# A change to a kernel

A Trainium2 kernel in raw Bass. Each change is traced through the code before it is run; then its result is given, and at the end why.

## The inputs

From the reference program:

~~~python
D_MODEL = 1024
BATCH = 1
SEQ = 128
DEPTH = 1
DEC_BATCH = 1
DEC_SEQ = 512
PAST_LEN = 128
GRID_W = 64
HEAD_DIM = 64
N_HEADS = 12
N_KV_HEADS = 4
GQA_GROUP = N_HEADS // N_KV_HEADS
ATTN_DIM = N_HEADS * HEAD_DIM
KV_DIM = N_KV_HEADS * HEAD_DIM
F_GROUPS = 4
F_HD = 64
F_DIM = F_GROUPS * F_HD
MIX_DIM = F_DIM + ATTN_DIM
IN_DIM = F_DIM + ATTN_DIM + 2 * KV_DIM
WINDOW = 128
Q_BLOCK = 128
ROPE_THETA = 10000.0
N_EXPERTS = 64
TOP_K = 8
N_EXPERT_GROUPS = 8
TOPK_GROUPS = 4
EXPERT_DIM = 256
SHARED_DIM = 256
ROUTED_SCALE = 2.5
MOE_BLOCK = 128
EPS = 1e-6
kernel_name = 'hybrid_fourier_swa_moe_diffusion_step'
_drawn_inputs = setup_inputs
def setup_inputs(seed: int = 0) -> dict:
    key = jax.random.key(seed)
    ks = jax.random.split(key, 24)
    f32 = jnp.float32
    def nrm(k, shape, scale):
        return jax.random.normal(k, shape, f32) * scale
    D = D_MODEL
    return {
        'x_prompt': nrm(ks[0], (BATCH, SEQ, D), 1.0),
        'x_sample': nrm(ks[1], (DEC_BATCH, DEC_SEQ, D), 1.0),
        'cache_k': nrm(ks[2], (DEC_BATCH, DEPTH, PAST_LEN, N_KV_HEADS, HEAD_DIM), 1.0),
        'cache_v': nrm(ks[3], (DEC_BATCH, DEPTH, PAST_LEN, N_KV_HEADS, HEAD_DIM), 1.0),
        'c': nrm(ks[4], (DEC_BATCH, D), 1.0),
        'c_ctx': nrm(ks[5], (D,), 1.0),
        'w_mod': nrm(ks[6], (DEPTH, D, 6 * D), 0.5 * D ** -0.5),
        'b_mod': nrm(ks[7], (DEPTH, 6 * D), 0.02),
        'norm1': 1.0 + nrm(ks[8], (DEPTH, D), 0.05),
        'w_in': nrm(ks[9], (DEPTH, D, IN_DIM), D ** -0.5),
        'w_fourier': nrm(ks[10], (DEPTH, F_GROUPS, F_HD, F_HD), F_HD ** -0.5),
        'sink': nrm(ks[11], (DEPTH, N_HEADS), 0.5),
        'w_out': nrm(ks[12], (DEPTH, MIX_DIM, D), MIX_DIM ** -0.5),
        'norm2': 1.0 + nrm(ks[13], (DEPTH, D), 0.05),
        'w_router': nrm(ks[14], (DEPTH, D, N_EXPERTS), D ** -0.5),
        'router_bias': nrm(ks[15], (DEPTH, N_EXPERTS), 0.01),
        'w_gate': nrm(ks[16], (DEPTH, N_EXPERTS, D, EXPERT_DIM), D ** -0.5),
        'w_up': nrm(ks[17], (DEPTH, N_EXPERTS, D, EXPERT_DIM), D ** -0.5),
        'w_down': nrm(ks[18], (DEPTH, N_EXPERTS, EXPERT_DIM, D), EXPERT_DIM ** -0.5),
        'ws_gate': nrm(ks[19], (DEPTH, D, SHARED_DIM), D ** -0.5),
        'ws_up': nrm(ks[20], (DEPTH, D, SHARED_DIM), D ** -0.5),
        'ws_down': nrm(ks[21], (DEPTH, SHARED_DIM, D), SHARED_DIM ** -0.5),
        'norm_f': 1.0 + nrm(ks[22], (D,), 0.05),
    }
def setup_inputs(seed=0):
    import zlib
    import numpy as np
    out = dict(_drawn_inputs(seed))
    spreads = {}
    factors = {'sink': 8.0}
    for name, (base, spread) in spreads.items():
        noise = np.random.default_rng([zlib.crc32(name.encode()), seed]).standard_normal(out[name].shape)
        drawn = base * np.exp(spread * noise) if base else spread * noise
        out[name] = __import__('jax').numpy.asarray(drawn.astype(out[name].dtype))
    for name, factor in factors.items():
        out[name] = (out[name] * factor).astype(out[name].dtype)
    return out
~~~

## The kernel

This version passes the check below. Parts that the changes do not touch are left out, as marked.

~~~python
from contextlib import ExitStack
import numpy as np
import concourse.bass as bass
from concourse import mybir
F32 = mybir.dt.float32
BF16 = mybir.dt.bfloat16
I32 = mybir.dt.int32
U32 = mybir.dt.uint32
ALU = mybir.AluOpType
ACT = mybir.ActivationFunctionType
AX = mybir.AxisListType.X
P = 128
D = 1024
KD = D // P
LAT = 4
T = 1 + LAT
NTOK = T * P
# ... lines 18 to 22 left out
E = 64
# ... lines 24 to 29 left out
R = 32
# ... lines 31 to 47 left out
TILES = tuple((n, u) for n, r in enumerate(ORDER) for u in range(UNITS[r]))
NQ = len(TILES) // 4
LAST = tuple((FIRST[n] + UNITS[r] - 1) // 4 for n, r in enumerate(ORDER))
XGROUPS = 14
XBLK = 4 * XGROUPS
NT = NQ + XBLK
SLOTS = 5
RBUF = 12
# ... lines 56 to 65 stand in the diff
    keep = np.zeros((P, C_N), np.float32)
    keep[:, C_ID:C_ID + P] = np.eye(P)
# ... lines 68 to 75 left out
    keep[:, C_COL] = a
    keep[:E, C_COL + 1] = key
# ... lines 78 to 83 stand in the diff
            tiles[ORDER[TILES[4 * b + j][0]], j, b] = 1.0
# ... lines 85 to 114 left out
def build(nc, x_prompt, x_sample, cache_k, cache_v, c, c_ctx, w_mod, b_mod, norm1, w_in, w_fourier, sink,
# ... lines 116 to 118 left out
    with ctx:
        def sb(name, shape, dt=F32):
# ... lines 121 to 127 stand in the diff
        xs = sb("xs", [P, T, D])
        reg_h = sb("reg_h", [P, 5120])
        reg_p = sb("reg_p", [P, 7680])
        reg_b = sb("reg_b", [P, 6144])
        reg_y = sb("reg_y", [P, 2560])
        def view(reg, off, *dims):
            n = int(np.prod(dims))
            v = reg[:, off:off + n]
            if len(dims) == 2:
                v = v.rearrange("p (a b) -> p a b", a=dims[0])
            if len(dims) == 3:
                v = v.rearrange("p (a b c) -> p a b c", a=dims[0], b=dims[1])
            return v
# ... lines 141 to 170 left out
        m_cs = view(reg_b, 4864, 2, 2, P)
        g1bc = view(ring, slot(0) + 4096, 2, D)
# ... lines 173 to 178 stand in the diff
        def halves(reg, off, n):
# ... lines 180 to 185 left out
        h2row = view(reg_y, 0, 2, D)
        b_oh = [halves(reg, off, 2 * TOPK * NT).rearrange("p (k v b) -> p k v b", k=TOPK, v=2)
                for reg, off in ((reg_h, 4224), (reg_y, 0))]
# ... lines 189 to 195 stand in the diff
        gm = view(reg_p, 6656, T, E)
        gate_s = view(reg_p, 6976, NQ + 1)
        gate_x = reg_p[:, 6976 + NQ:6976 + NQ + 1]
# ... lines 199 to 205 stand in the diff
        h_t = view(reg_y, 2048, 2, 2 * P)
        keep = sb("keep", [P, C_N])
        ident, ones, iota = keep[:, C_ID:C_ID + P], keep[:, C_ONE:C_ONE + P], keep[:, C_IOTA:C_IOTA + P]
# ... lines 209 to 248 left out
        ecol = view(reg_b, 3904, NT)
        pick = view(reg_b, 4224, 2, E)
# ... lines 251 to 266 left out
        shift = view(reg_b, 4832, E)
# ... lines 268 to 275 stand in the diff
        s_x = sem("tokens_in")
# ... lines 277 to 296 left out
        s_a2 = sem("a2_steps")
# ... lines 298 to 337 left out
        s_x2 = sem("outproj_read")
# ... lines 339 to 345 stand in the diff
        s_r = sem("logits_done")
        s_re = sem("logit_exp_ready")
        s_gm = sem("gates_ready")
        s_gmo = sem("gates_out")
        s_mm = sem("expert_mask_ready")
        s_rt = sem("routing_products_done")
# ... lines 352 to 362 left out
        s_tab = sem("tables_ready")
# ... lines 364 to 368 left out
        s_she = sem("shared_h_t_ready")
        s_shd = sem("shared_down_done")
        s_shm = sem("shared_gated")
        s_shx = sem("shared_added")
# ... lines 373 to 381 stand in the diff
        s_ht = sem("block_h_transposed")
        s_he = sem("block_h_t_ready")
        s_y = sem("block_down_done")
        s_ya = sem("block_y_by_act")
        s_yb = sem("block_y_by_dve")
        s_yo = [sem(f"scattered{i}") for i in range(2)]
        s_gc = sem("block_gates_ready")
        s_rowl = sem("last_token_row_in")
        s_du = sem("second_rows_summed_by_dve")
        s_zero = sem("zero_rows_out")
        s_kept = sem("kept_block_tokens_ready")
        s_epe = sem("extra_block_steps_by_pe")
        s_eact = sem("extra_block_steps_by_act")
        s_edve = sem("extra_block_steps_by_dve")
# ... lines 396 to 413 left out
        homes = (view(ring, slot(3), SLOT), view(ring, slot(0), SLOT), view(ring, slot(1), SLOT), view(reg_p, 0, SLOT),
                 view(ring, slot(2), SLOT))
# ... lines 416 to 419 left out
        def at_least(eng, s, value):
            if not isinstance(value, int) or value > 0:
                eng.wait_ge(s, value)
        def w_gu(home):
            return home[:, 0:4096].rearrange("p (w k f) -> p k w f", w=2, k=KD)
        def w_dn(home):
            return home[:, 4096:SLOT].rearrange("p (k n) -> p k n", k=2)
        n_even, n_odd = (NQ + 1) // 2, NQ // 2
# ... lines 428 to 452 left out
        KEPT = NQ - 2
        def scattered(b):
# ... lines 455 to 462 stand in the diff
        wmod_v = w_mod[0].rearrange("(p k) n -> p k n", p=P)
# ... lines 464 to 467 left out
        def _(sp):
# ... lines 469 to 524 left out
            def load_down(n, e):
                sp.dma_start(homes[n % SLOTS][:, 4096:SLOT], rows_of(wd_v, e)).then_inc(s_dn[n % SLOTS], 16)
# ... lines 527 to 529 left out
            sp.dma_start(ring[:, o + 4096:o + SLOT], ws_down[0].rearrange("(p k) n -> p (k n)", p=P)).then_inc(s_ring[SHARED], 16)
# ... lines 531 to 536 stand in the diff
# ... lines 537 to 542 left out
# ... lines 543 to 549 stand in the diff
                sp.wait_ge(s_g, LAST[n - SLOTS] + 1)
                load_gate_up(n, e[n])
            def next_down(n):
                sp.wait_ge(s_y, LAST[n - SLOTS] + 1)
# ... lines 554 to 565 left out
            groups = sp.value_load(trip[0:1, 0:1], min_val=0, max_val=XGROUPS)
            with sp.If(groups > 0):
                with sp.Fori(0, XGROUPS) as i:
                    with sp.If(i < groups):
# ... lines 570 to 576 stand in the diff
            sp.wait_ge(s_y, KEPT)
            sp.wait_ge(s_yo[0], 16 * (n_even - 1))
            sp.wait_ge(s_yo[1], groups * 64 + 16 * (n_odd - 1))
            sp.wait_ge(s_zero, 32)
# ... lines 581 to 599 left out
        def _(pool):
# ... lines 601 to 622 left out
            for cond in range(2):
                pool.tensor_tensor(a2bc[:, cond, :], a2bc[:, cond, :], n2bc, ALU.mult).then_inc(s_a2, 1)
# ... lines 625 to 717 stand in the diff
# ... lines 718 to 721 left out
            act.dma_start(keep[:], keep_c).then_inc(s_small, 16)
# ... lines 723 to 857 left out
            def shared_silu(t):
# ... lines 859 to 863 left out
                act.copy(up[:, t % 2, :], bank[2 + t % 2][:, F:2 * F])
# ... lines 865 to 875 stand in the diff
                act.copy(h2t[:, t, 0:4, :], bank[4][:, :].rearrange("p (a b) -> p a b", a=4)).then_inc(s_t2a, 1)
            logit_exp(T - 1)
            act.dma_start(nfbc, norm_f.rearrange("(a n) -> a n", a=1).to_broadcast([P, D])).then_inc(s_nf, 16)
            def shared_h_t(t):
                act.wait_ge(s_sht, t + 1)
                if t >= 2:
                    act.wait_ge(s_shd, t - 1)
                act.copy(h_t[:, t % 2, :], bank[4][:, 0:2 * P]).then_inc(s_she, 1)
# ... lines 884 to 890 stand in the diff
# ... lines 891 to 906 left out
# ... lines 907 to 928 stand in the diff
                act.activation(sg[:, p, :], bank[2 + p][:, 0:F], ACT.Silu).then_inc(s_sg, 1)
# ... lines 930 to 952 stand in the diff
            groups = act.value_load(trip[0:1, 0:1], min_val=0, max_val=XGROUPS)
            with act.If(groups > 0):
# ... lines 955 to 974 stand in the diff
            for t in range(T):
                act.wait_ge(s_x3, t + 1)
                act.activation(squared, xs[:, t, :], ACT.Square,
                               accum_out=ssq[:, 2 * T + t:2 * T + t + 1]).then_inc(s_ssq, 1)
# ... lines 979 to 982 left out
        def _(dve):
# ... lines 984 to 1183 left out
            for t in range(T):
# ... lines 1185 to 1205 left out
                if t == T - 1:
                    dve.wait_ge(s_h2a, T)
                    dve.tensor_tensor(h2row[:, t % 2, :], h2row[:, t % 2, :], sh2bc[:, cond, :], ALU.add).then_inc(s_h2, 1)
# ... lines 1209 to 1212 left out
            route(T - 2)
# ... lines 1214 to 1220 stand in the diff
# ... lines 1221 to 1224 left out
            dve.wait_ge(s_rt, 2)
# ... lines 1226 to 1229 left out
            link(dve.scalar_tensor_tensor(by_rank[0:E, 2, :], rank, scal[0:E, 0:1], iota[0:E, 0:E], ALU.is_equal, ALU.mult))
            dve.tensor_reduce(rank_e, by_rank[0:E, 2, :], AX, ALU.add).then_inc(s_ecol, 1)
# ... lines 1232 to 1237 stand in the diff
            link(dve.tensor_scalar(xb[:], over_i[:], 0.0, None, ALU.max))
            link(dve.tensor_tensor_scan(xinc[:], ones[:, 0:E], xb[:], float(NQ), ALU.mult, ALU.add))
# ... lines 1240 to 1249 left out
            link(dve.tensor_scalar(code_i, code.rearrange(flat), -BIG, None, ALU.add))
            link(dve.tensor_single_scalar(part_i, code_i, P - 1, ALU.bitwise_and))
# ... lines 1252 to 1259 stand in the diff
                    dve.wait_ge(s_tb, t - 1)
                    dve.wait_ge(s_oh, t - 1)
                    dve.wait_ge(s_ohr, t - 1)
                with nc.allow_low_precision("zeros, ones and tokens under 128 are exact"):
                    dve.tensor_tensor(hit, iota[:, 0:NT].unsqueeze(1).to_broadcast([P, TOPK, NT]),
                                      block_f[:, t, :].unsqueeze(2).to_broadcast([P, TOPK, NT]), ALU.is_equal).then_inc(s_hit, 1)
                    dve.wait_ge(s_hit, t + 1)
                    dve.tensor_scalar(blocks[:, :, 1, :], hit, scal[:, 0:1], None, ALU.mult)
                    dve.tensor_tensor(place, iota.unsqueeze(1).to_broadcast([P, TOPK, P]),
                                      place_f[:, t, :].unsqueeze(2).to_broadcast([P, TOPK, P]), ALU.is_equal).then_inc(s_oh, 1)
            link(dve.tensor_scalar(x_cmp, xinc, scal[:, 4:5], None, ALU.is_le))
            dve.tensor_reduce(x_e, x_cmp, AX, ALU.add).then_inc(s_ecol, 1)
            dve.wait_ge(s_tb, T)
            link(dve.tensor_copy(row_p, bank[6][:, NT:2 * NT]))
# ... lines 1274 to 1280 stand in the diff
            dve.tensor_copy(trip[:], tripn[:])
            dve.wait_ge(s_rt, 5)
# ... lines 1283 to 1288 stand in the diff
                dve.wait_ge(s_shd, t + 1)
                at_least(dve, s_shx, t)
                for hf in range(2):
                    cols = slice(512 * hf, 512 * hf + 512)
                    last = dve.tensor_tensor(sh_tmp[:, cols], bank[SHARED_BANKS[t][hf]][:, :], g2bc[:, min(t, 1), cols], ALU.mult)
# ... lines 1294 to 1306 stand in the diff
                dve.wait_ge(s_gc, cb + 1)
# ... lines 1308 to 1316 stand in the diff
            def gated(b, p):
                dve.wait_ge(s_sg, b + 1)
                at_least(dve, s_ht, b - 1)
                dve.tensor_tensor(hh[:, p, :], sg[:, p, :], bank[2 + p][:, F:2 * F], ALU.mult).then_inc(s_h, 1)
            def y_out(b):
                y_half(b, b % 2, scattered(b), gate_s[:, b:b + 1], y_banks(b)[1])
            def kept_tokens():
# ... lines 1324 to 1329 left out
                for i in range(2):
                    for t in range(T):
# ... lines 1332 to 1355 stand in the diff
            with dve.If(groups > 0):
                with dve.Fori(0, XGROUPS) as i:
# ... lines 1358 to 1372 stand in the diff
            dve.wait_ge(s_nf, 16)
# ... lines 1374 to 1379 left out
            def first_rows(t):
                rows = token_rows(4 * t)
# ... lines 1382 to 1436 left out
        def _(pe):
# ... lines 1438 to 1713 left out
            def gate_up(home, out, x_of, ks=range(KD)):
                w = w_gu(home)
                for k in ks:
                    last = pe.matmul(bank[out][:, :], x_of(k), w[:, k], start=(k == 0), stop=(k == KD - 1))
                return last
            def h_transposes(src):
                v = src.rearrange("p (q j) -> p j q", j=2)
                for j in range(2):
                    last = pe.transpose(bank[4][:, j * P:(j + 1) * P], v[:, j, :], ident)
                return last
# ... lines 1724 to 1730 left out
            def shared_h_t(t):
                pe.wait_ge(s_shh, t + 1)
                at_least(pe, s_she, t)
                h_transposes(sg_up[t]).then_inc(s_sht, 1)
            def shared_down(t):
# ... lines 1736 to 1744 stand in the diff
# ... lines 1745 to 1812 left out
# ... lines 1813 to 1845 stand in the diff
                p = b % 2
                tiles = [n for n, u in TILES[4 * b:4 * b + 4]]
# ... lines 1848 to 1856 stand in the diff
                for hf in range(2):
                    for i in range(2):
                        for j, n in enumerate(tiles):
# ... lines 1860 to 1936 stand in the diff
            pe.wait_ge(s_yb, KEPT + 1)
# ... lines 1938 to 1977 left out
~~~

## The check

Each version is built for the chip and then run in the instruction-level simulator with its race detector on. The run must end, and the outputs must be finite and agree with the reference within bounds. A version can fail by a data race, a semaphore race, a deadlock, NaN or inf, wrong values, a read of memory that it has not written, or a refusal by the build. The simulator fills memory that was never written with NaN and refuses most reads of bytes that still belong to an earlier tile. The race detector takes semaphore waits and drains, with what follows from them, as order. Queue order serves between TensorE's matmuls and transposes, except in the row-tile case below; on another engine it does not order a compute instruction's write after an earlier compute instruction's read, whatever the distance. It also counts as data races, when nothing orders them, two engines on one PSUM bank and 32-partition quadrant, reads included; two matmuls from different row tiles of one tiling mode into one bank and quadrant; and two Pool instructions in which different Q7 cores both read or both write the same 16 partitions, the cores being counted from each operand's start partition. A wait on an engine's compute instruction covers its earlier compute instructions. Most reads of SBUF or PSUM bytes last written under another tensor's name are refused, padding included.

## Change 1, to the kernel above

~~~diff
--- before.py
+++ after.py
@@ -56,10 +56,9 @@
 NROW = NTOK * TOPK
 SLOT = 6144
 LATER = 2 * KD
-ROW = D + E
 BIG = 65536.0
 HIT = 1e30
-C_ID, C_ONE, C_IOTA, C_VT, C_KEY, C_PERM, C_COL, C_N = 0, 128, 256, 384, 392, 456, 520, 525
+C_ID, C_ONE, C_IOTA, C_VT, C_KEY, C_PERM, C_COL, C_N = 0, 128, 256, 384, 392, 456, 520, 526
 D_ROPE, D_DFT, D_C64, D_S64, D_U, D_ML, D_MR, D_N = 0, 512, 768, 896, 1024, 1152, 1280, 1408
 def shape_constants():
     a = np.arange(P)
@@ -78,6 +77,7 @@
     keep[list(ORDER), C_COL + 2] = R * np.array(FIRST)
     keep[list(ORDER), C_COL + 3] = -R * (np.array(FIRST) + np.array([UNITS[r] for r in ORDER]))
     keep[:, C_COL + 4] = a + NQ
+    keep[:, C_COL + 5] = a // R
     tiles = np.zeros((E, 4, NQ), np.float32)
     for b in range(NQ):
         for j in range(4):
@@ -121,7 +121,9 @@
             return ctx.enter_context(nc.sbuf_tensor(name, shape, dt))
         def sem(name):
             return ctx.enter_context(nc.semaphore(name))
-        h2_dram = nc.dram_tensor("h2_rows", (NTOK, ROW), F32, kind="Internal").ap()
+        h2_dram = nc.dram_tensor("h2_rows", (NTOK, D), F32, kind="Internal").ap()
+        h2_quarters = h2_dram.rearrange("t (g q) -> (t g) q", g=4)
+        gates_dram = nc.dram_tensor("gate_rows", (NTOK, E), F32, kind="Internal").ap()
         y_dram = nc.dram_tensor("expert_rows", (NROW, D), F32, kind="Internal").ap()
         mod_dram = nc.dram_tensor("mod_rows", (6, 2, D), F32, kind="Internal").ap()
         ring = sb("ring", [P, 4 * SLOT])
@@ -173,6 +175,7 @@
         a2bc = view(ring, slot(1) + 4096, 2, D)
         sh2bc = view(reg_b, 2048, 2, D)
         n2bc = view(reg_b, 4096, D)
+        h2perm = view(reg_b, 4096, D)
         g2bc = view(reg_b, 0, 2, D)
         nfbc = view(reg_b, 2048, D)
         h2t = view(reg_p, 0, T, KD * P).rearrange("p t (k q) -> p t k q", k=KD)
@@ -189,7 +192,8 @@
         hits = [halves(reg, off, TOPK * NT).rearrange("p (k b) -> p k b", k=TOPK) for reg, off in ((reg_h, 3200), (reg_y, 1024))]
         row_p = view(reg_h, 3712, NT)
         tile_i = view(reg_h, 3840, NT).bitcast(U32)
-        xg = view(reg_h, 0, 2, ROW)
+        xq = view(reg_h, 0, 2, D)
+        xgate = view(reg_h, 2 * D, 2, E)
         xg_t = view(reg_h, 2176, 2, KD * P)
         hh = view(reg_h, 4224, 2, F)
         sg = view(reg_p, 6144, 2, F)
@@ -199,7 +203,8 @@
         yb = view(reg_y, 0, 2, D)
         token_hit = (view(reg_b, 5120, T, P), view(reg_b, 3072, T, P))
         token_at = view(reg_b, 4944, 2, T)
-        xt_x = xg[:, 0, 0:D]
+        xt_x = xq[:, 0, :]
+        quarter_at = view(reg_p, 7168, 4, NT).bitcast(U32)
         zeros = view(reg_b, 5120, D)
         gated_sum = view(reg_h, 0, D)
         squared = view(reg_h, D, D)
@@ -268,8 +273,9 @@
         x_cmp = view(reg_b, 4608, E)
         row_i = sb("row_i", [P, NT], U32)
         tok_i = sb("tok_i", [P, NT], U32)
-        tokc = sb("tokc", [P, 2], U32)
-        rowc = sb("rowc", [P, 2], U32)
+        tok_f = sb("tok_f", [P, NT])
+        tokc = sb("tokc", [P, 5], U32)
+        rowc = sb("rowc", [P, 1], U32)
         bank = [ctx.enter_context(nc.psum_tensor(f"bank{i}", [P, 512], F32)) for i in range(8)]
         s_c = sem("conditions_in")
         s_small = sem("small_inputs_in")
@@ -339,7 +345,8 @@
         s_x2r = sem("x2_ready")
         s_h2a = sem("h2_rows_scaled")
         s_h2 = sem("h2_rows_ready")
-        s_h2o = [sem(f"h2_rows_out{i}") for i in range(2)]
+        s_h2p = sem("h2_rows_in_quarters")
+        s_h2o = sem("h2_rows_out")
         s_t2 = sem("h2_transposed")
         s_t2a = sem("h2t_by_act")
         s_t2b = sem("h2t_by_dve")
@@ -373,9 +380,9 @@
         s_xg = [sem(f"gathered{i}") for i in range(2)]
         s_idx = sem("pool_index_copied")
         s_pool = sem("pool_wait_passed")
-        s_xt = sem("block_transposed")
-        s_xa = sem("block_t_by_act")
-        s_xb = sem("block_t_by_dve")
+        s_tokf = sem("row_tokens_ready")
+        s_rep = sem("row_tokens_spread")
+        s_xb = sem("block_rows_transposed")
         s_g = sem("block_gate_up_done")
         s_sg = sem("block_silu_ready")
         s_h = sem("block_h_ready")
@@ -455,8 +462,6 @@
             return 16 * (b // 2)
         def y_banks(b):
             return (0, 1) if b == KEPT else (5, 6)
-        def xt_banks(b):
-            return (5, 6) if b >= 2 and b % 2 == 0 and b < KEPT else (0, 1)
         wg_v = w_gate.rearrange("l e (p k) f -> (l e) p (k f)", p=P)
         wu_v = w_up.rearrange("l e (p k) f -> (l e) p (k f)", p=P)
         wd_v = w_down.rearrange("l e (p k) n -> (l e) p (k n)", p=P)
@@ -531,6 +536,9 @@
             sp.wait_ge(s_mta, 2 * T)
             for cond in range(2):
                 broadcast(g2bc[:, cond, :], mod_dram[5, cond:cond + 1, :], s_g2)
+            for t in range(T):
+                sp.wait_ge(s_h2p, t + 1)
+                sp.dma_start(h2_dram[t * P:(t + 1) * P, :], h2perm).then_inc(s_h2o, 16)
             sp.wait_ge(s_op, 2 * T)
             sp.wait_ge(s_x2, 2 * T)
             sp.wait_ge(s_h2a, T)
@@ -543,7 +551,7 @@
             load_gate_up(3, e[3])
             sp.wait_ge(s_shg, T)
             load_down(3, e[3])
-            sp.wait_ge(s_xg[0], 16)
+            sp.wait_ge(s_xg[0], 80)
             load_gate_up(4, e[4])
             def next_gate_up(n):
                 e[n] = sp.value_load(eid[0:1, n:n + 1], min_val=0, max_val=E - 1)
@@ -570,7 +578,7 @@
                         for j in range(4):
                             x = sp.value_load(eid[0:1, bass.ds(i * 4 + E + j, 1)], min_val=0, max_val=E - 1)
                             sp.wait_ge(s_y, KEPT)
-                            sp.wait_ge(s_epe, i * 16 + 4 * j + 1)
+                            sp.wait_ge(s_epe, i * 12 + 3 * j + 1)
                             sp.dma_start(homes[4][:, 0:2048], rows_of(wg_v, x)).then_inc(s_xw, 16)
                             sp.dma_start(homes[4][:, 2048:4096], rows_of(wu_v, x)).then_inc(s_xw, 16)
                             sp.dma_start(homes[4][:, 4096:SLOT], rows_of(wd_v, x)).then_inc(s_xw, 16)
@@ -625,93 +633,87 @@
             for cond in range(2):
                 pool.wait_ge(s_a2, cond + 1)
                 pool.tensor_tensor(a2bc[:, cond, :], a2bc[:, cond, :], n2bc, ALU.add).then_inc(s_a2, 1)
+            pool.wait_ge(s_a2, 4)
+            def quarters_first(t):
+                pool.wait_ge(s_h2, t + 1)
+                at_least(pool, s_h2o, 16 * t)
+                pool.tensor_copy(h2perm.rearrange("p (g k i) -> p g k i", g=4, k=KD),
+                                 h2row[:, t % 2, :].rearrange("p (g i k) -> p g k i", g=4, k=KD)).then_inc(s_h2p, 1)
             for t in range(T - 1):
                 pool.wait_ge(s_x2, 2 * t + 2)
                 pool.tensor_tensor(xs[:, t, :], xs[:, t, :], x2_tmp, ALU.add).then_inc(s_x2r, 1)
                 pool.wait_ge(s_h2a, t + 1)
                 pool.tensor_tensor(h2row[:, t % 2, :], h2row[:, t % 2, :], sh2bc[:, min(t, 1), :], ALU.add)\
                     .then_inc(s_h2, 1)
+                quarters_first(t)
+            quarters_first(T - 1)
             for t in range(T):
                 pool.wait_ge(s_shs, t + 1)
                 pool.tensor_tensor(sg_up[t], sg_up[t], up[:, t % 2, :], ALU.mult).then_inc(s_shh, 1)
-            pool.wait_ge(s_tab, 1)
-            for b in range(2):
-                pool.tensor_copy(tokc[:, b:b + 1], tok_i[:, b:b + 1]).then_inc(s_idx, 1)
-            pool.wait_ge(s_h2o[0], 48)
-            pool.wait_ge(s_h2o[1], 32)
+            pool.wait_ge(s_tab, 2)
+            pool.wait_ge(s_h2o, 16 * T)
             pool.wait_ge(s_gmo, 16)
-            def gather(p):
-                pool.indirect_dma_start(out=xg[:, p, :], out_offset=None, in_=h2_dram,
-                                        in_offset=bass.IndirectOffsetOnAxis(ap=tokc[:, p:p + 1], axis=0),
+            def gather(p, quarters, tokens):
+                for j in range(4):
+                    pool.indirect_dma_start(out=xq[:, p, 2 * P * j:2 * P * (j + 1)], out_offset=None, in_=h2_quarters,
+                                            in_offset=bass.IndirectOffsetOnAxis(ap=quarters(j), axis=0),
+                                            bounds_check=4 * NTOK - 1, oob_is_err=False).then_inc(s_xg[p], 16)
+                pool.indirect_dma_start(out=xgate[:, p, :], out_offset=None, in_=gates_dram,
+                                        in_offset=bass.IndirectOffsetOnAxis(ap=tokens, axis=0),
                                         bounds_check=NTOK - 1, oob_is_err=False).then_inc(s_xg[p], 16)
-            def scatter(cb, p, copied, earlier, by_act=None, by_dve=None):
-                at_least(pool, s_yo[p], earlier)
-                pool.sem_inc(s_pool, 1)
-                pool.tensor_copy(rowc[:, p:p + 1], row_i[:, bass.ds(cb, 1)]).then_inc(s_idx, 1)
-                pool.wait_ge(*(by_act or (s_ya, cb + 1)))
-                pool.wait_ge(*(by_dve or (s_yb, cb + 1)))
-                pool.wait_ge(s_idx, copied)
-                pool.sem_inc(s_pool, 1)
-                pool.indirect_dma_start(out=y_dram, out_offset=bass.IndirectOffsetOnAxis(ap=rowc[:, p:p + 1], axis=0),
+            def next_gather(b):
+                if b < NQ:
+                    if b >= 2:
+                        pool.wait_ge(s_xb, b - 1)
+                        pool.wait_ge(s_gc, b - 1)
+                    gather(b % 2, lambda j: quarter_at[:, j, b:b + 1], tok_i[:, b:b + 1])
+            def scatter(p, rows):
+                pool.indirect_dma_start(out=y_dram, out_offset=bass.IndirectOffsetOnAxis(ap=rows, axis=0),
                                         in_=yb[:, p, :], in_offset=None,
                                         bounds_check=NROW - 1, oob_is_err=False).then_inc(s_yo[p], 16)
-            COPIES = 2 * NQ + 1
-            pool.wait_ge(s_idx, 2)
-            gather(0)
-            gather(1)
-            copies = [2]
-            def next_gather(b):
-                if b < NQ:
-                    pool.wait_ge(s_xt, b - 1)
-                    pool.wait_ge(s_gc, b - 1)
-                    pool.tensor_copy(tokc[:, b % 2:b % 2 + 1], tok_i[:, b:b + 1]).then_inc(s_idx, 1)
-                    copies[0] += 1
-                    pool.wait_ge(s_idx, copies[0])
-                    gather(b % 2)
             def next_scatter(b):
-                copies[0] += 1
-                scatter(b, b % 2, copies[0], scattered(b))
-            next_gather(2)
-            next_gather(3)
+                pool.wait_ge(s_ya, b + 1)
+                pool.wait_ge(s_yb, b + 1)
+                scatter(b % 2, row_i[:, b:b + 1])
+            for b in range(3):
+                next_gather(b)
             pool.wait_ge(s_sht, T)
             pool.memset(zeros, 0.0).then_inc(s_idx, 1)
+            pool.wait_ge(s_idx, 1)
             for b in (KEPT, KEPT + 1):
-                pool.tensor_copy(rowc[:, b % 2:b % 2 + 1], row_i[:, b:b + 1]).then_inc(s_idx, 1)
-            copies[0] += 3
-            pool.wait_ge(s_idx, copies[0])
-            for p in range(2):
-                pool.indirect_dma_start(out=y_dram, out_offset=bass.IndirectOffsetOnAxis(ap=rowc[:, p:p + 1], axis=0),
+                pool.indirect_dma_start(out=y_dram, out_offset=bass.IndirectOffsetOnAxis(ap=row_i[:, b:b + 1], axis=0),
                                         in_=zeros, in_offset=None,
                                         bounds_check=NROW - 1, oob_is_err=False).then_inc(s_zero, 16)
-            for b in range(0, NQ, 2):
-                if b == 2:
-                    pool.wait_ge(s_zero, 32)
-                if b:
-                    next_scatter(b - 2)
-                    if b - 1 < KEPT:
-                        next_scatter(b - 1)
+            next_gather(3)
+            pool.wait_ge(s_zero, 32)
+            for b in range(KEPT):
                 next_gather(b + 4)
-                next_gather(b + 5)
+                next_scatter(b)
             pool.wait_ge(s_trip, 1)
             groups = pool.value_load(trip[0:1, 0:1], min_val=0, max_val=XGROUPS)
             with pool.If(groups > 0):
                 with pool.Fori(0, XGROUPS) as i:
                     with pool.If(i < groups):
                         for j in range(4):
-                            b, done = i * 4 + NQ + j, i * 8 + COPIES + 2 * j
-                            pool.wait_ge(s_xt, KEPT + 1)
-                            pool.wait_ge(s_gc, KEPT + 1)
-                            pool.wait_ge(s_epe, i * 16 + 4 * j + 1)
+                            b, done = i * 4 + NQ + j, i * 12 + 1 + 3 * j
+                            pool.wait_ge(s_xb, NQ)
+                            pool.wait_ge(s_gc, NQ)
+                            pool.wait_ge(s_epe, i * 12 + 3 * j + 1)
                             pool.wait_ge(s_edve, i * 16 + 4 * j + 1)
+                            pool.wait_ge(s_yo[1], i * 64 + 16 * (n_odd - 1 + j))
                             pool.sem_inc(s_pool, 1)
-                            pool.tensor_copy(tokc[:, 1:2], tok_i[:, bass.ds(b, 1)]).then_inc(s_idx, 1)
-                            pool.wait_ge(s_idx, done + 1)
+                            pool.tensor_copy(tokc[:, 0:4], quarter_at[:, :, bass.ds(b, 1)].rearrange("p j b -> p (j b)"))\
+                                .then_inc(s_idx, 1)
+                            pool.tensor_copy(tokc[:, 4:5], tok_i[:, bass.ds(b, 1)]).then_inc(s_idx, 1)
+                            pool.tensor_copy(rowc[:], row_i[:, bass.ds(b, 1)]).then_inc(s_idx, 1)
+                            pool.wait_ge(s_idx, done + 3)
                             pool.sem_inc(s_pool, 1)
-                            gather(1)
-                            scatter(b, 1, done + 2, i * 64 + 16 * (n_odd - 1 + j),
-                                    (s_eact, i * 16 + 4 * j + 5), (s_edve, i * 16 + 4 * j + 5))
-            pool.wait_ge(s_xg[0], 16 * n_even)
-            pool.wait_ge(s_xg[1], groups * 64 + 16 * n_odd)
+                            gather(1, lambda q: tokc[:, q:q + 1], tokc[:, 4:5])
+                            pool.wait_ge(s_eact, i * 12 + 3 * j + 4)
+                            pool.wait_ge(s_edve, i * 16 + 4 * j + 5)
+                            scatter(1, rowc[:])
+            pool.wait_ge(s_xg[0], 80 * n_even)
+            pool.wait_ge(s_xg[1], groups * 320 + 80 * n_odd)
         @block.scalar
         def _(act):
             n_chain = [0]
@@ -865,11 +867,9 @@
                 act.activation(sg_up[t], bank[2 + t % 2][:, 0:F], ACT.Silu).then_inc(s_shs, 1)
             for t in range(T):
                 if t >= 2:
-                    act.wait_ge(s_h2o[t % 2], 16 * (t // 2))
+                    act.wait_ge(s_h2p, t - 1)
                     act.wait_ge(s_t2, 2 * (t - 1))
                 norm2_of(t)
-                act.wait_ge(s_h2, t + 1)
-                act.dma_start(h2_dram[t * P:(t + 1) * P, 0:D], h2row[:, t % 2, :]).then_inc(s_h2o[t % 2], 16)
                 if t:
                     logit_exp(t - 1)
                 act.wait_ge(s_t2, 2 * t + 1)
@@ -884,7 +884,7 @@
             shared_silu(0)
             shared_silu(1)
             act.wait_ge(s_gm, T)
-            act.dma_start(h2_dram[:, D:ROW].rearrange("(t p) e -> p t e", t=T), gm).then_inc(s_gmo, 16)
+            act.dma_start(gates_dram.rearrange("(t p) e -> p t e", t=T), gm).then_inc(s_gmo, 16)
             act.wait_ge(s_rt, 4)
             act.copy(eid[:, 0:E], bank[7][0:1, 256:256 + E]).then_inc(s_eid, 1)
             def rows_of(t):
@@ -907,22 +907,17 @@
             shared_silu(4)
             shared_h_t(1)
             shared_h_t(2)
-            def xt_half(b, p, source=bank[0]):
-                act.wait_ge(s_xt, b + 1)
-                act.copy(xg_t[:, p, 0:512], source[:, :]).then_inc(s_xa, 1)
             def h_t_out(cb, p):
                 act.wait_ge(s_ht, cb + 1)
-                act.copy(h_t[:, p, :], bank[4][:, 0:2 * P]).then_inc(s_he, 1)
+                at_least(act, s_y, cb - 1)
+                act.copy(h_t[:, p, :], bank[4][:, 2 * P * p:2 * P * p + 2 * P]).then_inc(s_he, 1)
             def y_half(cb, p, scattered, gate, source=5):
                 act.wait_ge(s_y, cb + 1)
                 at_least(act, s_yo[p], scattered)
                 act.wait_ge(s_gc, cb + 1)
                 act.activation(yb[:, p, 0:512], bank[source][:, :], ACT.Copy, scale=gate).then_inc(s_ya, 1)
-            act.wait_ge(s_tab, 1)
-            xt_half(0, 0)
             shared_h_t(3)
             shared_h_t(4)
-            xt_half(1, 1)
             def silu(b, p):
                 act.wait_ge(s_g, b + 1)
                 at_least(act, s_h, b - 1)
@@ -930,23 +925,14 @@
             def y_out(b):
                 y_half(b, b % 2, scattered(b), gate_s[:, b:b + 1], y_banks(b)[0])
             act.sem_inc(s_eact, 1)
-            for b in range(0, KEPT - 1, 2):
-                if b == 2:
+            silu(0, 0)
+            act.wait_ge(s_shd, T)
+            for b in range(1, KEPT):
+                h_t_out(b - 1, (b - 1) % 2)
+                silu(b, b % 2)
+                if b == 1:
                     act.wait_ge(s_shx, T)
-                if b:
-                    y_out(b - 2)
-                silu(b, 0)
-                if b:
-                    y_out(b - 1)
-                silu(b + 1, 1)
-                h_t_out(b, 0)
-                for n in range(b + 2, b + 4):
-                    xt_half(n, n % 2, bank[xt_banks(n)[0]])
-                h_t_out(b + 1, 1)
-            y_out(KEPT - 3)
-            silu(KEPT - 1, 0)
-            y_out(KEPT - 2)
-            xt_half(KEPT + 1, 0, bank[xt_banks(KEPT + 1)[0]])
+                y_out(b - 1)
             h_t_out(KEPT - 1, 0)
             y_out(KEPT - 1)
             act.wait_ge(s_trip, 1)
@@ -955,20 +941,17 @@
                 with act.Fori(0, XGROUPS) as i:
                     with act.If(i < groups):
                         for j in range(4):
-                            act.wait_ge(s_xt, NQ)
-                            act.wait_ge(s_epe, i * 16 + 4 * j + 2)
-                            act.copy(xt_x[:, 0:512], bank[0][:, :]).then_inc(s_eact, 1)
-                            act.wait_ge(s_epe, i * 16 + 4 * j + 3)
+                            act.wait_ge(s_epe, i * 12 + 3 * j + 2)
                             act.activation(sg[:, 0, :], bank[2][:, 0:F], ACT.Silu).then_inc(s_eact, 1)
-                            act.wait_ge(s_epe, i * 16 + 4 * j + 4)
+                            act.wait_ge(s_epe, i * 12 + 3 * j + 3)
                             act.copy(h_t[:, 0, :], bank[4][:, 0:2 * P]).then_inc(s_eact, 1)
-                            act.wait_ge(s_epe, i * 16 + 4 * j + 5)
+                            act.wait_ge(s_epe, i * 12 + 3 * j + 4)
                             act.wait_ge(s_yo[1], i * 64 + 16 * (n_odd - 1 + j))
                             act.wait_ge(s_edve, i * 16 + 4 * j + 3)
                             act.activation(yb[:, 1, 0:512], bank[5][:, :], ACT.Copy, scale=gate_x).then_inc(s_eact, 1)
             silu(KEPT, 1)
+            h_t_out(KEPT, 1)
             silu(KEPT + 1, 0)
-            h_t_out(KEPT, 1)
             y_half(KEPT, 1, groups * 64 + scattered(KEPT), gate_s[:, KEPT:KEPT + 1], y_banks(KEPT)[0])
             h_t_out(KEPT + 1, 0)
             y_out(KEPT + 1)
@@ -1214,7 +1197,7 @@
             gates(T - 2)
             route(T - 1)
             cnt, cnt_col = bank[1][:, 0:E], bank[7][0:E, 128:129]
-            scal = keep[:, C_COL:C_COL + 5]
+            scal = keep[:, C_COL:C_COL + 6]
             dve.wait_ge(s_rt, 1)
             dve.tensor_scalar(key_col[0:E], cnt_col, float(E), scal[0:E, 1:2], ALU.mult, ALU.add)
             link(dve.scalar_tensor_tensor(key_row, cnt, float(E), keep[:, C_KEY:C_KEY + E], ALU.mult, ALU.add))
@@ -1232,6 +1215,7 @@
             placed = bank[0][:, 0:T * E].rearrange("p (t e) -> p t e", t=T)
             ends = view(reg_b, 4544, E)
             dve.wait_ge(s_rt, 3)
+            dve.wait_ge(s_h2o, 16 * T)
             dve.tensor_copy(ends, bank[5][:, 0:E])
             link(dve.scalar_tensor_tensor(over_i[:], bank[5][:, E:2 * E], P - 1.0, count, ALU.add, ALU.add))
             link(dve.tensor_single_scalar(over_i[:], over_i[:], 7, ALU.arith_shift_right))
@@ -1252,8 +1236,7 @@
             link(dve.tensor_copy(place_f.rearrange(flat), part_i))
             link(dve.tensor_single_scalar(part_i, code_i, 7, ALU.logical_shift_right))
             link(dve.tensor_copy(block_f.rearrange(flat), part_i))
-            dve.wait_ge(s_h2o[0], 48)
-            dve.wait_ge(s_h2o[1], 32)
+            dve.wait_ge(s_h2p, T)
             for t in range(T):
                 place, blocks, hit = a_oh[t % 2], b_oh[t % 2], hits[t % 2]
                 if t >= 2:
@@ -1274,7 +1257,11 @@
             link(dve.scalar_tensor_tensor(row_i[:], bank[6][:, 0:NT], float(NROW), row_p, ALU.add, ALU.add))
             link(dve.tensor_scalar(tile_i, row_i[:], 10, 7, ALU.logical_shift_right, ALU.logical_shift_left))
             link(dve.tensor_single_scalar(tok_i[:], row_i[:], P - 1, ALU.bitwise_and))
+            dve.tensor_tensor(tok_f[:], tok_i[:], tile_i, ALU.add).then_inc(s_tokf, 1)
             dve.tensor_tensor(tok_i[:], tok_i[:], tile_i, ALU.bitwise_or).then_inc(s_tab, 1)
+            dve.wait_ge(s_rep, 1)
+            dve.tensor_scalar(quarter_at[:, :, 0:NQ], bank[6][:, 2 * NT:2 * NT + 4 * NQ].rearrange("p (j b) -> p j b", j=4),
+                              4.0, scal[:, 5:6], ALU.mult, ALU.add).then_inc(s_tab, 1)
             link(dve.tensor_scalar(xall[:], xinc[0:1, E - 1:E], -float(NQ), None, ALU.add))
             link(dve.tensor_scalar(tripf[:], iota[0:1, 0:XGROUPS], 4.0, xall[:], ALU.mult, ALU.is_lt))
             link(dve.tensor_reduce(tripn[:], tripf[:], AX, ALU.add))
@@ -1283,6 +1270,9 @@
             dve.tensor_scalar(eid[:, E:E + XBLK], bank[5][0:1, 0:XBLK], float(E - 1), None, ALU.min).then_inc(s_trip, 1)
             for j in range(4):
                 dve.tensor_copy(ecol[R * j:R * j + R, 0:NQ], bank[7][R * j:R * j + R, j * NQ:(j + 1) * NQ])
+            dve.wait_ge(s_rt, 6)
+            dve.tensor_scalar(quarter_at[:, :, NQ:NT], bank[7][:, 4 * NQ + XBLK:4 * NQ + 5 * XBLK].rearrange("p (j b) -> p j b", j=4),
+                              4.0, scal[:, 5:6], ALU.mult, ALU.add)
             link(dve.tensor_copy(ecol[:, NQ:NT], bank[7][:, 4 * NQ:4 * NQ + XBLK]))
             dve.wait_ge(s_g2, 32)
             def shared_sum(t):
@@ -1294,13 +1284,13 @@
                 last.then_inc(s_shm, 1)
                 dve.wait_ge(s_shm, t + 1)
                 dve.tensor_tensor(xs[:, t, :], xs[:, t, :], sh_tmp, ALU.add).then_inc(s_shx, 1)
-            def xt_half(b, p, source=bank[1]):
-                dve.wait_ge(s_xt, b + 1)
-                dve.tensor_copy(xg_t[:, p, 512:1024], source[:, :]).then_inc(s_xb, 1)
-            def block_gates(b, p, expert, gate):
-                dve.wait_ge(s_xt, b + 1)
-                dve.scalar_tensor_tensor(pick[:, p, :], iota[:, 0:E], expert, xg[:, p, D:ROW], ALU.is_equal, ALU.mult,
-                                         accum_out=gate).then_inc(s_gc, 1)
+            def x_in(b):
+                p = b % 2
+                dve.wait_ge(s_xg[p], 80 * (b // 2 + 1))
+                at_least(dve, s_g, b - 1)
+                dve.transpose(xg_t[:, p, :], xq[:, p, :]).then_inc(s_xb, 1)
+                dve.scalar_tensor_tensor(pick[:, p, :], iota[:, 0:E], ecol[:, b:b + 1], xgate[:, p, :], ALU.is_equal, ALU.mult,
+                                         accum_out=gate_s[:, b:b + 1]).then_inc(s_gc, 1)
             def y_half(cb, p, scattered, gate, source=6):
                 dve.wait_ge(s_y, cb + 1)
                 at_least(dve, s_yo[p], scattered)
@@ -1308,9 +1298,6 @@
                 dve.tensor_scalar(yb[:, p, 512:1024], bank[source][:, :], gate, None, ALU.mult).then_inc(s_yb, 1)
             shared_sum(0)
             shared_sum(1)
-            def x_in(b):
-                xt_half(b, b % 2, bank[xt_banks(b)[1]])
-                block_gates(b, b % 2, ecol[:, b:b + 1], gate_s[:, b:b + 1])
             x_in(0)
             shared_sum(2)
             x_in(1)
@@ -1332,24 +1319,15 @@
                         last = dve.tensor_scalar(token_hit[i][:, t, :], iota, token_at[:, i, t:t + 1], None, ALU.is_equal)
                 last.then_inc(s_kept, 1)
             dve.sem_inc(s_edve, 1)
-            for b in range(0, KEPT - 1, 2):
+            for b in range(KEPT):
+                gated(b, b % 2)
+                if b < 2:
+                    shared_sum(3 + b)
+                x_in(b + 2)
                 if b == 4:
                     kept_tokens()
-                if b:
-                    y_out(b - 2)
-                gated(b, 0)
-                if b:
+                if b >= 1:
                     y_out(b - 1)
-                gated(b + 1, 1)
-                if b == 0:
-                    shared_sum(3)
-                    shared_sum(4)
-                for n in range(b + 2, b + 4):
-                    x_in(n)
-            y_out(KEPT - 3)
-            gated(KEPT - 1, 0)
-            y_out(KEPT - 2)
-            x_in(KEPT + 1)
             y_out(KEPT - 1)
             dve.wait_ge(s_trip, 1)
             groups = dve.value_load(trip[0:1, 0:1], min_val=0, max_val=XGROUPS)
@@ -1358,15 +1336,15 @@
                     with dve.If(i < groups):
                         for j in range(4):
                             b = i * 4 + NQ + j
-                            dve.wait_ge(s_xt, NQ)
-                            dve.wait_ge(s_epe, i * 16 + 4 * j + 2)
-                            dve.tensor_copy(xt_x[:, 512:1024], bank[1][:, :]).then_inc(s_edve, 1)
-                            dve.wait_ge(s_eact, i * 16 + 4 * j + 1)
-                            dve.scalar_tensor_tensor(pick[:, 1, :], iota[:, 0:E], ecol[:, bass.ds(b, 1)], xg[:, 1, D:ROW],
+                            dve.wait_ge(s_epe, i * 12 + 3 * j + 1)
+                            dve.wait_ge(s_eact, i * 12 + 3 * j + 1)
+                            dve.wait_ge(s_xg[1], i * 320 + 80 * (n_odd + j + 1))
+                            dve.transpose(xt_x, xq[:, 1, :]).then_inc(s_edve, 1)
+                            dve.scalar_tensor_tensor(pick[:, 1, :], iota[:, 0:E], ecol[:, bass.ds(b, 1)], xgate[:, 1, :],
                                                      ALU.is_equal, ALU.mult, accum_out=gate_x).then_inc(s_edve, 1)
-                            dve.wait_ge(s_eact, i * 16 + 4 * j + 3)
+                            dve.wait_ge(s_eact, i * 12 + 3 * j + 2)
                             dve.tensor_tensor(hh[:, 0, :], sg[:, 0, :], bank[2][:, F:2 * F], ALU.mult).then_inc(s_edve, 1)
-                            dve.wait_ge(s_epe, i * 16 + 4 * j + 5)
+                            dve.wait_ge(s_epe, i * 12 + 3 * j + 4)
                             dve.wait_ge(s_yo[1], i * 64 + 16 * (n_odd - 1 + j))
                             dve.wait_ge(s_edve, i * 16 + 4 * j + 3)
                             dve.tensor_scalar(yb[:, 1, 512:1024], bank[6][:, :], gate_x, None, ALU.mult).then_inc(s_edve, 1)
@@ -1736,9 +1714,6 @@
                 pe.wait_ge(s_she, t + 1)
                 if t == 3:
                     pe.wait_ge(s_shm, 3)
-                if t == 4:
-                    pe.wait_ge(s_xa, 2)
-                    pe.wait_ge(s_xb, 2)
                 down(shared, SHARED_BANKS[t], h_t[:, t % 2, :]).then_inc(s_shd, 1)
             def shared_up(t, k0, k1):
                 if t >= 2 and k0 == 0:
@@ -1813,33 +1788,28 @@
             pe.matmul(bank[7][:, 0:4 * NQ], rank_e.to_broadcast([E, P]), tiles[:], start=True, stop=True)
             pe.matmul(bank[7][:, 4 * NQ:4 * NQ + XBLK], x_e.to_broadcast([P, P]), ident[:, 0:XBLK], start=True, stop=True)\
               .then_inc(s_rt, 1)
-            def block_transposes(b, p, gathered, banks=(0, 1)):
-                pe.wait_ge(s_xg[p], gathered)
-                v = xg[:, p, 0:D].rearrange("p (q k) -> p k q", k=KD)
-                for k in range(KD):
-                    last = pe.transpose(bank[banks[k // 4]][:, (k % 4) * P:(k % 4 + 1) * P], v[:, k, :], ident)
-                last.then_inc(s_xt, 1)
-            def x_in(b):
-                if xt_banks(b)[0] == 5:
-                    at_least(pe, s_ya, b - 2)
-                    at_least(pe, s_yb, b - 2)
-                block_transposes(b, b % 2, 16 * (b // 2 + 1), xt_banks(b))
-            def block_h(cb, p):
-                pe.wait_ge(s_h, cb + 1)
-                at_least(pe, s_he, cb)
-                h_transposes(hh[:, p, :]).then_inc(s_ht, 1)
-            def block_gate_up(b):
+            def block_h(b):
+                pe.wait_ge(s_h, b + 1)
+                at_least(pe, s_he, b - 1)
+                v = hh[:, b % 2, :].rearrange("p (c r j) -> p j c r", j=2, r=R)
+                for j in range(2):
+                    for c in range(4):
+                        o = 2 * P * (b % 2) + j * P
+                        last = pe.matmul(bank[4][R * c:R * c + R, o:o + P], v[:, j, c, :], ident, start=True, stop=True)
+                last.then_inc(s_ht, 1)
+            def block_gate_up(b, between=None):
                 p = b % 2
                 tiles = [n for n, u in TILES[4 * b:4 * b + 4]]
-                pe.wait_ge(s_xa, b + 1)
                 pe.wait_ge(s_xb, b + 1)
                 at_least(pe, s_h, b - 1)
                 for n in sorted(set(tiles)):
                     if FIRST[n] >= 4 * b:
                         pe.wait_ge(*gate_up_in(n))
                 for k in range(KD):
+                    if k == KD // 2 and between:
+                        between()
                     for j, n in enumerate(tiles):
-                        last = pe.matmul(bank[2 + p][R * j:R * j + R, :], xg_t[:, p, k * P + R * j:k * P + R * j + R],
+                        last = pe.matmul(bank[2 + p][R * j:R * j + R, :], xg_t[:, p, 8 * R * j + R * k:8 * R * j + R * k + R],
                                          w_gu(homes[n % SLOTS])[:, k], start=(k == 0), stop=(k == KD - 1))
                 last.then_inc(s_g, 1)
             def block_down(b):
@@ -1848,9 +1818,6 @@
                 pe.wait_ge(s_he, b + 1)
                 at_least(pe, s_ya, min(b, KEPT))
                 at_least(pe, s_yb, min(b, KEPT))
-                if (b % 2 == 0 and b < KEPT - 1) or b == KEPT:
-                    pe.wait_ge(s_xa, min(b + 3, NQ))
-                    pe.wait_ge(s_xb, min(b + 3, NQ))
                 for n in sorted(set(tiles)):
                     if FIRST[n] >= 4 * b:
                         pe.wait_ge(*down_in(n))
@@ -1860,77 +1827,67 @@
                             last = pe.matmul(bank[y_banks(b)[hf]][R * j:R * j + R, :], h_t[:, p, i * P + R * j:i * P + R * j + R],
                                              w_dn(homes[n % SLOTS])[:, i, 512 * hf:512 * hf + 512], start=(i == 0), stop=(i == 1))
                 last.then_inc(s_y, 1)
+            pe.wait_ge(s_tokf, 1)
+            for j in range(4):
+                o = 2 * NT + NQ * j
+                for g in range(4):
+                    last = pe.matmul(bank[6][R * g:R * g + R, o:o + NQ], ident[:, R * j:R * j + R], tok_f[:, 0:NQ],
+                                     start=True, stop=True)
+            last.then_inc(s_rep, 1)
+            for j in range(4):
+                o = 4 * NQ + XBLK * (j + 1)
+                for g in range(4):
+                    last = pe.matmul(bank[7][R * g:R * g + R, o:o + XBLK], ident[:, R * j:R * j + R], tok_f[:, NQ:NT],
+                                     start=True, stop=True)
+            last.then_inc(s_rt, 1)
             shared_down(0)
             shared_h_t(2)
             shared_down(1)
             shared_h_t(3)
-            pe.wait_ge(s_tab, 1)
+            pe.wait_ge(s_tab, 2)
             pe.wait_ge(s_trip, 1)
             pe.wait_ge(s_shm, 1)
             shared_down(2)
-            block_transposes(0, 0, 16)
             groups = pe.value_load(trip[0:1, 0:1], min_val=0, max_val=XGROUPS)
             shared_h_t(4)
             pe.sem_inc(s_epe, 1)
             pe.wait_ge(s_shm, 2)
             block_gate_up(0)
-            block_transposes(1, 1, 16)
             shared_down(3)
-            block_gate_up(1)
             shared_down(4)
-            block_h(0, 0)
+            block_gate_up(1, lambda: block_h(0))
             pe.wait_ge(s_shm, 4)
-            x_in(2)
-            block_h(1, 1)
-            pe.wait_ge(s_shm, T)
-            x_in(3)
-            for b in range(2, KEPT - 1, 2):
-                block_down(b - 2)
-                block_gate_up(b)
+            block_down(0)
+            for b in range(2, KEPT):
+                block_gate_up(b, lambda: block_h(b - 1))
                 block_down(b - 1)
-                block_gate_up(b + 1)
-                block_h(b, 0)
-                for n in range(b + 2, b + 4):
-                    x_in(n)
-                block_h(b + 1, 1)
-            block_down(KEPT - 3)
-            block_gate_up(KEPT - 1)
-            block_down(KEPT - 2)
-            pe.wait_ge(s_xa, KEPT + 1)
-            pe.wait_ge(s_xb, KEPT + 1)
-            x_in(KEPT + 1)
-            block_h(KEPT - 1, 0)
+            block_h(KEPT - 1)
             block_down(KEPT - 1)
             with pe.If(groups > 0):
                 with pe.Fori(0, XGROUPS) as i:
                     with pe.If(i < groups):
                         for j in range(4):
                             b = i * 4 + NQ + j
-                            pe.wait_ge(s_xa, NQ)
-                            pe.wait_ge(s_xb, NQ)
-                            pe.wait_ge(s_xg[1], i * 64 + 16 * (n_odd + j + 1))
-                            v = xg[:, 1, 0:D].rearrange("p (q k) -> p k q", k=KD)
-                            for k in range(KD):
-                                last = pe.transpose(bank[k // 4][:, (k % 4) * P:(k % 4 + 1) * P], v[:, k, :], ident)
-                            last.then_inc(s_epe, 1)
-                            pe.wait_ge(s_eact, i * 16 + 4 * j + 2)
                             pe.wait_ge(s_edve, i * 16 + 4 * j + 2)
                             pe.wait_ge(s_xw, i * 192 + 48 * (j + 1))
-                            gate_up(homes[4], 2, lambda k: xt_x[:, k * P:(k + 1) * P]).then_inc(s_epe, 1)
+                            for k in range(KD):
+                                for u in range(4):
+                                    last = pe.matmul(bank[2][R * u:R * u + R, :], xt_x[:, 8 * R * u + R * k:8 * R * u + R * k + R],
+                                                     w_gu(homes[4])[:, k], start=(k == 0), stop=(k == KD - 1))
+                            last.then_inc(s_epe, 1)
                             pe.wait_ge(s_edve, i * 16 + 4 * j + 4)
-                            pe.wait_ge(s_eact, i * 16 + 4 * j + 1)
+                            pe.wait_ge(s_eact, i * 12 + 3 * j + 1)
                             h_transposes(hh[:, 0, :]).then_inc(s_epe, 1)
-                            pe.wait_ge(s_eact, i * 16 + 4 * j + 4)
+                            pe.wait_ge(s_eact, i * 12 + 3 * j + 3)
                             pe.wait_ge(s_ya, KEPT)
                             pe.wait_ge(s_yb, KEPT)
-                            pe.wait_ge(s_eact, i * 16 + 4 * j + 1)
+                            pe.wait_ge(s_eact, i * 12 + 3 * j + 1)
                             pe.wait_ge(s_edve, i * 16 + 4 * j + 1)
                             down(homes[4], (5, 6), h_t[:, 0, :]).then_inc(s_epe, 1)
             block_gate_up(KEPT)
-            block_gate_up(KEPT + 1)
-            block_h(KEPT, 1)
+            block_gate_up(KEPT + 1, lambda: block_h(KEPT))
             block_down(KEPT)
-            block_h(KEPT + 1, 0)
+            block_h(KEPT + 1)
             block_down(KEPT + 1)
             pe.wait_ge(s_kept, 1)
             pe.wait_ge(s_ya, KEPT + 1)
~~~

### Trace

1. Inventory, in diff order.
- Constants: ROW goes, C_N becomes 526, and a keep column holds `a // R`.
- DRAM: `h2_dram` becomes [640, 1024] with a quarter view, and `gates_dram` is new.
- Views: `h2perm` (reg_b 4096), `xq` (reg_h 0..2048), `xgate` (2048..2176), `quarter_at` (reg_p 7168, 4*NT), `xt_x` now on `xq`. Tensors: `tok_f` new, `tokc` 5 wide, `rowc` 1 wide.
- Semaphores: s_h2p, a single s_h2o, s_tokf and s_rep come; s_xt and s_xa go. xt_banks goes.
- SP: h2 rows go out from SP; thresholds change to 80 and 12/3.
- Pool: quarters_first, gathers of five DMAs, scatter offsets straight from row_i outside the extra blocks.
- ACT: xt_half goes, h_t_out uses two halves of bank 4, three extra steps per block.
- DVE: tok_f, two quarter_at writes (banks 6 and 7), and x_in by `dve.transpose`.
- PE: block_transposes goes, block_h uses column tiles, and two 16-matmul groups spread tokens into banks 6 and 7.

2. Does the permuted layout give the right values? `h2perm` column 256g+32k+i holds h2 column 256g+8i+k, that is, weight row p=32g+i and k. `quarter_at` is 4*tok[32j+s] + p//32 on partition p=32g+s. So `xq[32g+s, 256j+32k+i]` is quarter g of token 32j+s. By the Trainium skill's VectorE page, the DVE transposes independent 32x32 blocks, so `xg_t[32g+i, 256j+32k+s]` is h2[token 32j+s, 8(32g+i)+k]. The matmul slices `8 * R * j + R * k`, 32 wide, which agrees. For the spreading, `ident[:, R*j:R*j+R]` as stationary gives out[s,b]=tok_f[32j+s,b] in each group g. Values agree.

3. Do the new views fit? `b_oh` at reg_h 4224 uses 8*NT words within 5120, so NT<=112 and NQ<=56. `quarter_at` needs at most 448 words from 7168, under 7680. Bank 6 ends at 2NT+4NQ<=448, bank 7 at 4NQ+280<=504. Both stay inside 512 columns.

4. Is `h2perm` safe? Pool waits s_a2 4 before overwriting n2bc, and each later copy waits `s_h2o, 16 * t`, so trip t=1 needs 16 and t=4 needs 64. SP waits s_h2p t+1 before each DMA. ACT waits `s_h2p, t - 1` before norm2_of(t), so row t-2 has been read. DVE waits s_h2o 80 before `ends`, and s_h2p 5 before the one-hot tables take reg_y. Some other reg_b uses lie in unshown lines. The printed ones are ordered.

5. Gather counts: five DMAs of 16 make 80 per block. x_in(0) waits 80 on slot 0, x_in(2) waits 160, and in the extras s_xg[1] is i*320+80*(n_odd+j+1). Pool's next_gather(2) waits s_xb 1 and s_gc 1, so DVE has read both xq and xgate for block 0. These close.

6. Bank 4 is now split into halves; can PE write one half while ACT reads the other? The memory page makes bank and quadrant the unit, so different columns do not help. On `s_he`, block_h(b) itself only waits `at_least(pe, s_he, b - 1)`. In the loop, however, block_down(b-1) precedes gate_up(b+1) with block_h(b), and block_down(b-1) waits `s_he, b`. For b=1, block_down(0) waits s_he 1 before gate_up(2). In the tail, block_down(KEPT) waits s_he KEPT+1 before block_h(KEPT+1). For block_h(0), shared_down(4) waits s_she 5. The neighbouring waits supply the order.

7. Bank 6 in the spread: DVE reads it for `row_p` and `row_i`, then increments s_tokf from a later DVE instruction. PE waits `s_tokf, 1` before writing columns from 2*NT, and DVE waits `s_rep, 1` before reading them. PE next writes bank 7, so no bank 6 conflict arises there.

8. Bank 7 in the spread. On PE, the printed order is:
- `pe.matmul(bank[7][:, 0:4 * NQ], ...)` and the XBLK matmul with `.then_inc(s_rt, 1)`, which is the fifth increment, since the new one is awaited as 6;
- `pe.wait_ge(s_tokf, 1)`;
- 16 matmuls to bank 6, then inc s_rep;
- 16 matmuls to `bank[7][R * g:R * g + R, o:o + XBLK]`, all four quadrants, then inc s_rt to 6.

On DVE the order is: tok_f with inc s_tokf, tok_i, wait s_rep 1, quarter_at from bank 6, the trip arithmetic, wait s_rt 5, the eid write with inc s_trip, then for j=0..3 `dve.tensor_copy(ecol[R * j:R * j + R, 0:NQ], bank[7][R * j:R * j + R, j * NQ:(j + 1) * NQ])`, and only then `dve.wait_ge(s_rt, 6)`.

9. What orders those four copies against the second bank 7 group? One possibility is PE waiting for DVE: between the fifth and sixth s_rt increments its only wait is s_tokf, incremented long before the copies. PE's wait on s_trip comes after the group, and s_trip is incremented before the copies anyway. The other possibility is DVE waiting for PE: before the copies it has s_rep 1, which precedes the bank 7 matmuls on PE, and s_rt 5, which precedes them too. The s_rt 6 wait follows the copies. So neither direction is ordered. The columns differ (0..4NQ against 4NQ+56 and up), but the PSUM page counts bank and quadrant, and the check says the same, reads included. Copy j=0 reads quadrant 0, which the g=0 matmuls write. This is an unordered pair.

10. Could the s_rt 5 wait really be the sixth group's? If the printed group were an earlier increment, the sixth would not be reached by the new one alone. The earlier code read both bank 7 areas after s_rt 5, so the printed group is the fifth. The last copies, `ecol[:, NQ:NT]` from bank 7, come after the s_rt 6 wait and are ordered. Only the four copies are exposed.

11. Remaining places. Extras: PE steps per block are 3, ACT's 3, DVE's 4, and the thresholds i*12+3j and i*16+4j match. Gather waits epe 3j+1 and edve 4j+1, the values after the previous block; no cycle appears. Removed s_xt and s_xa have no printed remaining wait. `rowc` and `tokc` are rewritten only after the previous scatter is awaited by `s_yo[1]`. Nothing worse appears.

12. Weighing: layout, gather counts and bank 4 hold. The bank 7 reads against the newly added spread group hold no order on any schedule. The forecast is a data race reported as a PSUM bank conflict between PE and DVE on bank 7.

Verdict before the run: it fails with a data race (chance of passing: 7 in 100).

### Result

The version failed with a data race.

~~~text
PsumBankConflict: PSUM bank conflict (core 0): DVE READ(bank7) and the earlier PE WRITE(bank7) both use PSUM bank 7, partitions 0-31, and nothing orders them: the earlier instruction is PE instruction #1103 and engine DVE is only synchronized with PE instructions through #1090.
Prior Instruction I-7241 :  PE Matmult out=[dt.float32@bank7_set+420:[[512, 32], [1, 56]]] in=[dt.float32@tok_f_set+49:[[105, 128], [1, 56]], dt.float32@keep_set+96:[[526, 128], [1, 32]]] start_tensor_calc=True stop_tensor_calc=True tile_size=(128, 32) tile_position=(0, 0) 
Current Instruction I-4890 : DVE TensorCopy out=[dt.float32@reg_b_set+3904:[[6144, 32], [1, 49]]] in=[dt.float32@bank7_set:[[512, 32], [1, 49]]] 
~~~

## Trying a fix

Step 9 found this fault. DVE TensorCopy I-4890 is copy j=0 into ecol, 49 columns of bank 7. PE Matmult I-7241 belongs to the new 56-column spread, at +420. PE #1103 lies past #1090, so `s_rt` 6 must be awaited before all four copies.

~~~diff
--- before.py
+++ after.py
@@ -1269,7 +1269,7 @@
             dve.wait_ge(s_rt, 5)
             dve.tensor_scalar(eid[:, E:E + XBLK], bank[5][0:1, 0:XBLK], float(E - 1), None, ALU.min).then_inc(s_trip, 1)
+            dve.wait_ge(s_rt, 6)
             for j in range(4):
                 dve.tensor_copy(ecol[R * j:R * j + R, 0:NQ], bank[7][R * j:R * j + R, j * NQ:(j + 1) * NQ])
-            dve.wait_ge(s_rt, 6)
             dve.tensor_scalar(quarter_at[:, :, NQ:NT], bank[7][:, 4 * NQ + XBLK:4 * NQ + 5 * XBLK].rearrange("p (j b) -> p j b", j=4),
                               4.0, scal[:, 5:6], ALU.mult, ALU.add)
~~~

All printed bank 7 reads that follow the fifth `s_rt` increment now also follow the sixth, which sits on the last matmul of the spread. No cycle arises: PE reaches it after `s_tokf` alone, which DVE has incremented earlier. Counts and space stay as they were. The remaining risk is a second fault hidden behind this early stop, in the new block loop, in the reuse of reg_b and reg_p, or at left-out lines. Chance of passing: 80 in 100.

The patched version passed the check.

The run confirms that waiting for `s_rt` 6 ahead of the four copies removes the race, and that nothing behind it fails the check; the patched version was not run on a chip. It cures the fault, giving up only the overlap of these copies with the spread. The cause's "must be awaited" is too strong: PE could instead wait for the copies before its second group. No other printed place needs mending.

## Why change 1 failed

The rule that decides is that two engines on one PSUM bank and quadrant need an order whatever their columns, reads included; the check and the Trainium skill's PSUM page state it. Before the change, `s_rt` 5 rose only after both matmuls of the one printed bank 7 group, so it covered the copies. On a chip, where the accesses overlap in time (not run), that page reports `PSUM_COLLISION` and mostly wrong data for colliding reads.

The trace in hindsight. The forecast before the run was right, and step 9 decided it. Steps 3 and 10 leaned on left-out lines: the body of `halves`, and the earlier `s_rt` increments. Step 10 also passes over ACT's copy of bank 7 into `eid` after `s_rt` 4. No printed line orders that read before the new group, so its order rests on left-out lines; the patched run found no fault there. The message gives NQ=49 and NT=105, so bank 6 ends at column 406 and bank 7 at 476, inside step 3's bounds. The failing run does not by itself test bank 4, the layout or the gather counts. The patched version leaves all three as the change wrote them and passes, block_h's `at_least(pe, s_he, b - 1)` included, in line with steps 2, 5 and 6.

To carry over. When a change adds a PE group to a PSUM bank that another engine already reads or writes, check that every such access to a bank and quadrant the group writes, whatever its columns, is ordered before or after the new group: a wait for the old count alone does not put the access after it.
